# A change to a kernel

A Trainium2 kernel in raw Bass. Each change is traced through the code before it is run; then its result is given, and at the end why.

## The inputs

From the reference program:

~~~python
D_MODEL = 2048
BATCH = 1
SEQ = 256
DEPTH = 2
N_MIXERS = 2
N_A_LAYERS = (DEPTH + 1) // 2
N_B_LAYERS = DEPTH // 2
DA_HEAD_DIM = 128
DA_HEADS = D_MODEL // (2 * DA_HEAD_DIM)
SW_HEAD_DIM = 64
SW_HEADS = D_MODEL // SW_HEAD_DIM
SW_KV_HEADS = SW_HEADS // 8
SW_GROUP = SW_HEADS // SW_KV_HEADS
SW_QKV_WIDTH = (SW_HEADS + 2 * SW_KV_HEADS) * SW_HEAD_DIM
WINDOW = 128
Q_BLOCK = 128
D_FF = 4 * D_MODEL
ROPE_THETA = 10000.0
LN_EPS = 1e-5
ALPHA = (2 * DEPTH) ** 0.25
BETA = (8 * DEPTH) ** -0.25
N_MOD = 6
kernel_name = "hybrid_diffattn_swa_sink_deepnorm_adaln"
_drawn_inputs = setup_inputs
def setup_inputs(seed: int = 0) -> dict:
    key = jax.random.key(seed)
    ks = jax.random.split(key, 24)
    f32 = jnp.float32
    def nrm(k, shape, s):
        return jax.random.normal(k, shape, f32) * s
    D = D_MODEL
    return {
        "x": nrm(ks[0], (BATCH, SEQ, D), 1.0),
        "c": nrm(ks[1], (BATCH, D), 1.0),
        "w_ada": nrm(ks[2], (DEPTH, D, N_MOD * D), 0.2 * D ** -0.5),
        "b_ada": nrm(ks[3], (DEPTH, N_MOD * D), 0.02),
        "ln_mix_g": 1.0 + nrm(ks[4], (DEPTH, D), 0.02),
        "ln_mix_b": nrm(ks[5], (DEPTH, D), 0.02),
        "ln_mlp_g": 1.0 + nrm(ks[6], (DEPTH, D), 0.02),
        "ln_mlp_b": nrm(ks[7], (DEPTH, D), 0.02),
        "w_up": nrm(ks[8], (DEPTH, D, D_FF), D ** -0.5),
        "w_down": nrm(ks[9], (DEPTH, D_FF, D), BETA * D_FF ** -0.5),
        "a_w_qkv": nrm(ks[10], (N_A_LAYERS, D, 3 * D), D ** -0.5),
        "a_w_o": nrm(ks[11], (N_A_LAYERS, D, D), BETA * D ** -0.5),
        "a_lambda_q1": nrm(ks[12], (N_A_LAYERS, DA_HEAD_DIM), 0.1),
        "a_lambda_k1": nrm(ks[13], (N_A_LAYERS, DA_HEAD_DIM), 0.1),
        "a_lambda_q2": nrm(ks[14], (N_A_LAYERS, DA_HEAD_DIM), 0.1),
        "a_lambda_k2": nrm(ks[15], (N_A_LAYERS, DA_HEAD_DIM), 0.1),
        "a_subln_g": 1.0 + nrm(ks[16], (N_A_LAYERS, 2 * DA_HEAD_DIM), 0.02),
        "b_w_qkv": nrm(ks[17], (N_B_LAYERS, D, SW_QKV_WIDTH), D ** -0.5),
        "b_b_qkv": nrm(ks[18], (N_B_LAYERS, SW_QKV_WIDTH), 0.02),
        "b_sinks": nrm(ks[19], (N_B_LAYERS, SW_HEADS), 0.5),
        "b_w_o": nrm(ks[20], (N_B_LAYERS, D, D), BETA * D ** -0.5),
        "b_b_o": nrm(ks[21], (N_B_LAYERS, D), 0.02),
    }
def setup_inputs(seed=0):
    import zlib
    import numpy as np
    out = dict(_drawn_inputs(seed))
    spreads = {}
    factors = {'a_lambda_q2': 3.091,
     'a_lambda_k2': 3.1,
     'a_subln_g': 22.42,
     'b_b_qkv': 7.227,
     'b_sinks': 8.0,
     'b_b_o': 3.819}
    for name, (base, spread) in spreads.items():
        noise = np.random.default_rng([zlib.crc32(name.encode()), seed]).standard_normal(out[name].shape)
        drawn = base * np.exp(spread * noise) if base else spread * noise
        out[name] = __import__('jax').numpy.asarray(drawn.astype(out[name].dtype))
    for name, factor in factors.items():
        out[name] = (out[name] * factor).astype(out[name].dtype)
    return out
~~~

## The kernel

This version passes the check below. Parts that the changes do not touch are left out, as marked.

~~~python
import math
from contextlib import ExitStack
import numpy as np
import concourse.bass as bass
from concourse import mybir
F32 = mybir.dt.float32
F32R = mybir.dt.float32r
BF16 = mybir.dt.bfloat16
ALU = mybir.AluOpType
ACT = mybir.ActivationFunctionType
AX_X = mybir.AxisListType.X
ds = bass.ds
P = 128
D = 2048
S = 256
NT = S // P
DEPTH = 2
KT = D // P
NC = 512
NCH = D // NC
SUB = 8
SPLITS = 6
Q = 4
RAW = 5
DFF = 4 * D
QUARTERS = DFF // D
HA, DHA = 8, 128
HB, DHB, KVB = 32, 64, 4
# ... lines 29 to 33 left out
SCALE_B = DHB ** -0.5
ADA_W = 1024
# ... lines 36 to 55 stand in the diff
T0_FIRST = 2
T0_B = T0_FIRST + 16 + 4 * QUARTERS
# ... lines 58 to 64 stand in the diff
MLP_ADA = {1: [5], 2: [1, 5], 4: [1, 3, 5, 7], 5: [0, 1, 3, 5, 7], 6: [0, 1, 3, 5, 6, 7]}
ADA_A = {0: [], 2: [4, 5], 4: [1, 3, 5, 7], 5: [0, 1, 2, 5, 6], 6: [0, 1, 2, 4, 6, 7], 7: [0, 1, 2, 4, 5, 6, 7],
# ... lines 67 to 79 left out
def raw_place(b, n):
    q, part = raw_order(b)[n]
# ... lines 82 to 96 left out
    def at(self, plus=0, times=1, over=1):
        return ((self.n // over) + plus) * times
# ... lines 99 to 101 left out
        self.ada = Count()
        self.t0 = Count()
        self.t1 = Count()
# ... lines 105 to 111 left out
def trunk(nc, x_in, c_in, w_ada, b_ada, ln_mix_g, ln_mix_b, ln_mlp_g, ln_mlp_b, w_up, w_down,
          a_w_qkv, a_w_o, a_lambda_q1, a_lambda_k1, a_lambda_q2, a_lambda_k2, a_subln_g,
          b_w_qkv, b_b_qkv, b_sinks, b_w_o, b_b_o, ident_in, mask_in, rope_a_in, rope_b_in, out):
    with ExitStack() as ctx:
# ... lines 116 to 121 left out
        def sem(name):
            return ctx.enter_context(nc.semaphore(name))
# ... lines 124 to 127 left out
        h_hi = sb("h_hi", [P, KT, S], F32R)
        h_lo = sb("h_lo", [P, KT, S], F32R)
# ... lines 130 to 136 left out
        acc = sb("acc", [P, 2, ADA_W])
        gate = sb("gate", [P, D])
        bc = sb("bc", [P, 2, 2, NC])
        work = sb("work", [P, 3, NT, NC])
        ident = sb("ident", [P, P])
        ones = sb("ones", [P, P])
# ... lines 143 to 148 left out
        cvec = sb("cvec", [P, P])
        zeros = sb("zeros", [P, 8])
        lnvec = sb("lnvec", [P, 4, DEPTH, KT])
        bvec = sb("bvec", [P, DEPTH * 6 * KT])
        mod = sb("mod", [P, 8 * KT])
        s1 = sb("s1", [P, KT])
# ... lines 155 to 161 left out
        sink = sb("sink", [P, HB])
        small = sb("small", [P, 2, 8, 4])
# ... lines 164 to 173 stand in the diff
        k_a = flat[:, 1024:2048].rearrange("p (k s) -> p k s", s=S)
        v_a = flat[:, 2048:3072].rearrange("p (t n) -> p t n", t=NT)
# ... lines 176 to 190 left out
        pair = ctx.enter_context(nc.psum_tensor("pair", [P, 2, NT, NC], F32))
        turn = ctx.enter_context(nc.psum_tensor("turn", [P, 2, 2 * NC], F32))
# ... lines 193 to 202 left out
        T = [turn[:, 0].rearrange("p (k s) -> p k s", s=S), turn[:, 1].rearrange("p (k s) -> p k s", s=S)]
# ... lines 204 to 209 left out
        pre_arrived = [sem(f"pre_arrived{i}") for i in range(PRE_SLOTS)]
        ada_added = sem("ada_added")
        piece_taken = sem("piece_taken")
        x_turned = sem("x_turned")
        x_taken = sem("x_taken")
# ... lines 215 to 217 left out
        first_ready = sem("first_ready")
        zeroed = sem("zeroed")
        t_full = [sem("t0_full"), sem("t1_full")]
        t_free = [sem("t0_free"), sem("t1_free")]
        roped = sem("roped")
        f_ready = sem("f_ready")
        h_hi_ready = sem("h_hi_ready")
# ... lines 225 to 238 left out
        cleared = sem("cleared")
        vec_in = sem("vec_in")
        silu_e = sem("silu_e")
        lam_in = sem("lam_in")
        silu_ready = sem("silu_ready")
        x_loaded = sem("x_loaded")
        x_affine = sem("x_affine")
        stored = sem("stored")
        slots = {}
        for name in ("s0", "s1", "a0", "a1", "pv", "ot"):
            slots[name] = (sem(name + "_full"), sem(name + "_free"))
# ... lines 250 to 265 left out
        def chunk(tile):
            return tile.rearrange("p t n -> p (t n)").rearrange("p (k s) -> p k s", s=S)
        def wait(eng, s, value):
            if not (isinstance(value, int) and value <= 0):
                eng.wait_ge(s, value)
        def span(start, n):
            return slice(start, start + n)
        def w_rows(w, row, col):
            return w[span(row, 4 * P), span(col, NC)].rearrange("(k p) n -> p k n", p=P)
# ... lines 275 to 279 left out
        def _(sp):
            st = State()
            def load_ada(src):
                a = st.ada
                if a.n >= PRE + ADA_SLOTS:
                    sp.wait_ge(ada_added, a.at(1))
                sp.dma_start(ada_w[:, a.n % ADA_SLOTS], src).then_inc(ada_arrived[a.n % ADA_SLOTS], 16)
                a.n += 1
            def load_pre(n):
                a = st.ada
                for a.n in range(a.n, a.n + n):
                    old = a.n - PRE_SLOTS
                    if old in PE_PIECES:
# ... lines 293 to 303 stand in the diff
                    sp.wait_ge(used, raw_used(quarter - RAW))
# ... lines 305 to 312 stand in the diff
                    load_raw(Q * b.n + q, src(q))
                    for n in ada:
# ... lines 315 to 317 left out
            def half_stream(layer, part, half):
                k = iter(range(KT))
                return lambda: ada_src(layer, part, half, next(k))
# ... lines 321 to 328 stand in the diff
            for i, v in enumerate((ln_mix_g, ln_mix_b, ln_mlp_g, ln_mlp_b)):
                sp.dma_start(R[32 * i:32 * i + 32, 0, P:2 * P],
                             v.rearrange("l (k p) -> (l k) p", p=P)).then_inc(vec_in, 16)
# ... lines 332 to 356 stand in the diff
            st.block.n += 2
            def qkv_a(col):
                return lambda q: w_rows(a_w_qkv[0], q * 4 * P, col)
            for i in range(2, 12):
                load_block(qkv_a(i % 3 * D + i // 3 * NC), ADA_A[PIECES_A[i]], of_a)
            def paired(w, i):
                def src(q):
# ... lines 364 to 370 left out
            def mlp(layer):
# ... lines 372 to 377 left out
                parts = [(1, 0), (1, 1), (1, 3), (1, 4), (0, 5)] if layer == 0 else [(1, 5)]
                tiles = iter([ada_src(l, part, half, kt) for l, part in parts for half in range(2) for kt in range(KT)])
# ... lines 380 to 403 left out
        def _(act):
# ... lines 405 to 432 left out
                def run():
                    act.wait_ge(t_full[0], st.t0.at(1))
                    wait(act, f_ready, st.up.at())
                    act.activation(SQ.rearrange("p t n -> p (t n)"), turn[:, 0], ACT.Square)
                    act.activation(f_hi[:, 4 * j:4 * j + 4], T[0], ACT.Square).then_inc(t_free[0], 1)
                    st.t0.n += 1
                    st.up.n += 1
                return run
            def turned_half(dst, t, scale):
                def run():
                    act.wait_ge(t_full[0], st.t0.at(1))
                    act.activation(dst[:, :, t * P:(t + 1) * P], T_a, ACT.Copy, scale=scale).then_inc(t_free[0], 1)
                    st.t0.n += 1
                return run
            def turned_pair(dst, b, t, scale):
                def run():
                    act.wait_ge(t_full[0], st.t0.at(1))
                    act.activation(dst[:, :, t * P:(t + 1) * P],
                                   pair[:, (b + 1) % 2, t].rearrange("p (k s) -> p k s", s=P), ACT.Copy,
                                   scale=scale).then_inc(t_free[0], 1)
                    st.t0.n += 1
                return run
            def k_turned(t):
                def run():
                    wait(act, y_clear, 2)
                    act.wait_ge(t_full[0], st.t0.at(1))
                    src = pair[:, 0, t].rearrange("p (k s) -> p k s", s=P)
                    for a in range(2):
                        rows = slice(a * DHB, (a + 1) * DHB)
                        last = act.activation(k_b[rows, a, :, t * P:(t + 1) * P], src[rows], ACT.Copy)
                    last.then_inc(t_free[0], 1)
                    st.t0.n += 1
                return run
            def v_place():
                act.wait_ge(vb_ready, 1)
                v = R_b[:, :, 256:512].rearrange("p t (g e) -> p t g e", g=KVB)
                for e in (0, DHB):
                    act.activation(v_b[:, 0:2, :, e:e + DHB], v, ACT.Copy)
                    last = act.activation(v_b[:, 2, :, e:e + DHB], v[:, 0], ACT.Copy, scale=not_first[:, 0:1])
# ... lines 472 to 475 left out
            def load_bc(slot, *rows):
                wait(act, bc_free[slot], st.bc[slot])
                for i, (row, n) in enumerate(rows):
                    dst = bc[:, slot].rearrange("p a n -> p (a n)")[:, NC * i:NC * i + n]
# ... lines 480 to 484 left out
            def load_last_rows():
                act.wait_ge(ada_added, ADA_SLOTS + 12 * 2 * KT)
# ... lines 487 to 490 left out
            ln_rows = {}
            def load_affine(j):
# ... lines 493 to 504 stand in the diff
            def norm(site, base):
                def xn_chunk(c):
                    xn(*CHUNKS[c])
                def scale(c):
                    j = CHUNKS[c][1]
                    act.wait_ge(chunk_turned, 8 * (site - 1) + c + 1)
                    wait(act, h_ready, base + c - 3)
                    for i in range(4):
                        k = 4 * j + i
                        ins = act.activation(scaled(c)[:, i], bank(c)[:, i], ACT.Identity,
                                             bias=s2[:, k:k + 1], scale=s1[:, k:k + 1])
                    ins.then_inc(chunk_scaled, 1)
# ... lines 517 to 551 left out
            act.wait_ge(t_full[0], 1)
            act.activation(cvec[:], turn[:, 0, 0:P], ACT.Copy).then_inc(t_free[0], 1)
            act.wait_ge(t_full[0], 2)
            act.activation(lnvec[:].rearrange("p a l k -> p (a l k)"), turn[:, 0, P:2 * P], ACT.Copy)
            act.activation(bvec[:].rearrange("p (l k) -> p l k", l=DEPTH), turn[:, 0, 2 * P:4 * P].rearrange("p (l k) -> p l k", l=DEPTH)[:, :, 0:6 * KT],
                           ACT.Copy).then_inc(t_free[0], 1)
# ... lines 558 to 572 stand in the diff
                    act.wait_ge(nb_ready, u + 1)
                    wait(act, a_ready, u)
                    for h in range(2):
                        last = act.activation(p_a[:, h, 0:nk], scores_a[:, h * 2 * P:h * 2 * P + nk], ACT.Exp,
                                              bias=small[:, u % 2, 1, h:h + 1], scale=1.0,
                                              accum_out=small[:, u % 2, 2, h:h + 1])
                    last.then_inc(slots["s0"][1], 1)
                def turned(u):
                    n = (u % 2 + 1) * P
                    act.wait_ge(slots["a0"][0], u + 1)
                    wait(act, slots["pv"][0], u)
                    act.activation(at_a[:, 0:n], turned_a[:, 0:n], ACT.Copy).then_inc(slots["a0"][1], 1)
# ... lines 585 to 698 left out
        def _(dve):
            st = State()
            def link(ins):
                st.steps += 1
                ins.then_inc(step, 1)
                dve.wait_ge(step, st.steps)
            def split_lo(n):
                b = st.block
                slot, k = raw_place(b.n, n)
                dve.wait_ge(hi_ready, b.at(0, SUB) + n + 1)
                dve.tensor_tensor(w_lo[:, slot, k:k + 2], raw[:, slot, k:k + 2],
                                  w_hi[:, (b.n * SUB + n) % SPLITS].bitcast(F32), ALU.subtract).then_inc(lo_ready, 1)
            def pre_tile():
                n = st.ada.n
# ... lines 713 to 731 stand in the diff
                kt, half = a.n % KT, (a.n // KT) % 2
                src = ada_w[:, a.n % ADA_SLOTS]
                dve.wait_ge(ada_arrived[a.n % ADA_SLOTS], a.at(1 - PRE // ADA_SLOTS, 16, over=ADA_SLOTS))
                if kt == 0:
                    ins = dve.tensor_scalar(acc[:, half], src, cvec[:, 0:1], None, ALU.mult)
                else:
                    dve.wait_ge(ada_added, a.at(ADA_SLOTS))
                    ins = dve.scalar_tensor_tensor(acc[:, half], src, cvec[:, kt:kt + 1],
# ... lines 740 to 756 stand in the diff
            def gate_part(half, k):
                def run():
                    if k == 0:
                        bc_wait(half, 1)
                    dve.wait_ge(t_full[1], st.t1.at(1))
                    dve.scalar_tensor_tensor(gate[:, half * ADA_W + k * NC:half * ADA_W + (k + 1) * NC],
                                             turn[:, 0, 0:NC], 1.0, bc[:, half, k], ALU.add,
                                             ALU.add).then_inc(t_free[1], 1)
                    st.t1.n += 1
                    if k == 1:
                        dve.wait_ge(t_free[1], st.t1.at())
                        dve.sem_inc(bc_free[half], 1)
                return run
            def gate_out(half, slot=None):
                def run():
                    sl = half if slot is None else slot
                    bc_wait(sl, 1)
                    dve.wait_ge(t_full[1], st.t1.at(1))
                    dve.scalar_tensor_tensor(gate[:, half * ADA_W:(half + 1) * ADA_W], turn[:, 1], 1.0,
                                             bc[:, sl].rearrange("p a n -> p (a n)"),
                                             ALU.add, ALU.add).then_inc(t_free[1], 1)
                    st.t1.n += 1
                    dve.wait_ge(t_free[1], st.t1.at())
                    dve.sem_inc(bc_free[sl], 1)
# ... lines 781 to 807 left out
                def run():
                    dve.wait_ge(t_free[0], st.t0.at(1))
                    dve.tensor_tensor(f_lo[:, 4 * i:4 * i + 4], chunk(SQ), f_hi[:, 4 * i:4 * i + 4].bitcast(F32),
                                      ALU.subtract).then_inc(f_ready, 1)
                    st.t0.n += 1
                return run
            def down_add(j):
                def run(b, pp):
                    block_done(b)
                    dve.wait_ge(evacuated, b - 5)
                    dve.tensor_tensor(cols(y, j), pair[:, pp], cols(y, j), ALU.add).then_inc(evacuated, 1)
# ... lines 819 to 825 left out
                def run(b, pp):
                    down_add(j)(b, pp)
                    dve.wait_ge(evacuated, b + 3)
                    link(dve.tensor_tensor(cols(y, j), cols(y, j), over_t(gate[:, j * NC:(j + 1) * NC]), ALU.mult))
                    dve.wait_ge(x_affine, st.affine)
                    residual(j)
                return run
            def out_a(j, done=None):
                def run(b, pp):
                    if done:
                        dve.wait_ge(used, done + SPLITS)
                    else:
                        block_done(b)
                    dve.tensor_tensor(cols(y, j), pair[:, pp], over_t(gate[:, j * NC:(j + 1) * NC]),
                                      ALU.mult).then_inc(evacuated, 1)
                    dve.wait_ge(evacuated, b + 3)
                    residual(j)
# ... lines 843 to 862 left out
                def run(b, pp):
                    out_b_first(j)(b, pp)
                    out_b_second(j)
                return run
            J = NCH - 1
# ... lines 868 to 936 left out
            def rope_straight(n):
                half = DHB // 2
                src = R_b[:, :, 0:n * DHB].rearrange("p t (h e) -> p t h e", e=half)
                link(dve.tensor_tensor(src, src, tab(rope_b, 0, 2 * n, half), ALU.mult))
            def rope_q(i):
# ... lines 942 to 946 left out
                def second():
                    rope_straight(8)
                    dve.tensor_tensor(R_b, R_b, SQ_b, ALU.add).then_inc(roped, 1)
                return first, second
            def rope_k(b, pp):
# ... lines 952 to 955 left out
                for a in range(2):
                    ins = dve.tensor_tensor(kk[:, :, :, a],
# ... lines 958 to 984 stand in the diff
                dve.wait_ge(t_free[1], st.t1.at())
                scale, shift = mod[:, (k + 1) * KT:(k + 2) * KT], mod[:, k * KT:(k + 1) * KT]
                link(dve.scalar_tensor_tensor(s1[:], scale, 1.0, lnvec[:, g, layer], ALU.add, ALU.mult))
                link(dve.scalar_tensor_tensor(s2[:], scale, 1.0, lnvec[:, g + 1, layer], ALU.add, ALU.mult))
                link(dve.tensor_tensor(s2[:], s2[:], shift, ALU.add))
            def norm(site, layer, g):
                def split_chunk(c):
# ... lines 992 to 995 left out
                    dve.tensor_tensor(h_lo[at], scaled(c), h_hi[at].bitcast(F32), ALU.subtract).then_inc(h_ready, 1)
# ... lines 997 to 1016 left out
                def run():
                    bc_wait(j % 2, 2)
                    link(dve.tensor_tensor(cols(x, j), cols(x, j), over_t(bc[:, j % 2, 0]), ALU.mult))
                    dve.tensor_tensor(cols(x, j), cols(x, j), over_t(bc[:, j % 2, 1]), ALU.add).then_inc(x_affine, 1)
                    st.affine += 1
                    dve.wait_ge(x_affine, st.affine)
                    dve.sem_inc(bc_free[j % 2], 1)
# ... lines 1024 to 1046 left out
            def constants():
                dve.wait_ge(loads, 16 * 3)
                dve.wait_ge(ident_arrived, 16)
                dve.tensor_scalar(not_first[:], ident[:, 0:1], -1.0, 1.0, ALU.mult, ALU.add)
                dve.tensor_copy(mask[:], mask32[:])
                link(dve.tensor_copy(ident16[:], ident[:]))
            def lambdas():
# ... lines 1054 to 1056 left out
                link(dve.tensor_scalar(gsub[:], cvec[:, 32:34], 1.0 - LAM_INIT, None, ALU.mult))
            def tiles(n):
                for _ in range(n):
                    pre_tile()
# ... lines 1061 to 1104 stand in the diff
                    dve.wait_ge(slots["s0"][0], u + 1)
                    dve.tensor_reduce(small[:, u % 2, 1, 0:2], scores_a.rearrange("p (h k) -> p h k", h=2)[:, :, 0:nk],
                                      AX_X, ALU.max, negate=True).then_inc(nb_ready, 1)
                def combine(u):
# ... lines 1109 to 1111 left out
                    wait(dve, slots["a0"][0], u)
                    wait(dve, orstd_ready, u - 1)
# ... lines 1114 to 1119 left out
                def lo(u):
                    j, qt = u // 2, u % 2
                    dve.wait_ge(oh_ready, u + 1)
                    for e in range(2):
                        at = (slice(None), 2 * j + e, slice(qt * P, (qt + 1) * P))
                        ins = dve.scalar_tensor_tensor(f_lo[at], turned_a[:, e * P:(e + 1) * P], gsub[:, e:e + 1],
# ... lines 1126 to 1144 left out
            def mlp(layer, site, g):
                norm(site, layer, g)
                block_(n0=READY)
                dve.wait_ge(y_clear, (1, 3)[layer])
                halves = (10, 2)[layer]
                for b in range(8 * QUARTERS - 1):
                    it, i = b // 8, b % 8
                    last = it == QUARTERS - 1
                    k = mlp_sum(b, halves)
# ... lines 1154 to 1160 stand in the diff
                        hooks[7] = affine(site, b)
                    block_(before=(down_last if last else down_add)(i - 4) if i >= 4 else None,
                           later=up_lo(i) if i < 4 else None, ada=mlp_pieces(b, halves), hooks=hooks)
# ... lines 1164 to 1218 left out
            def link(ins):
                st.steps += 1
                ins.then_inc(pstep, 1)
                pool.wait_ge(pstep, st.steps)
# ... lines 1223 to 1252 left out
        def _(pe):
            st = State()
            tcount = (st.t0, st.t1)
            def turn_tile(i, src):
# ... lines 1257 to 1260 left out
                mm.then_inc(t_full[i], 1)
                tcount[i].n += 1
            def mod_sum(at=1):
                pe.wait_ge(ada_added, st.ada.at(KT + ADA_SLOTS))
                wait(pe, t_free[1], st.t1.at())
                if at == 0:
                    pe.wait_ge(t_free[0], st.t0.at())
                half = (st.ada.n // KT) % 2
                for k in range(8):
                    mm = pe.matmul(turn[:, at, k:k + 1], acc[:, half, k * P:(k + 1) * P], ones[:, 0:1],
                                   start=True, stop=True)
# ... lines 1272 to 1277 stand in the diff
                half = (st.ada.n // KT) % 2
                for k in range(2):
                    mm = pe.matmul(turn[:, 1, k * NC:(k + 1) * NC], ones[:], acc[:, half, k * NC:(k + 1) * NC],
                                   start=True, stop=True)
                mm.then_inc(t_full[1], 1)
                st.ada.n += KT
                st.t1.n += 1
            def gate_half(half, k):
                def run():
                    pe.wait_ge(ada_added, st.ada.at(KT + ADA_SLOTS))
                    pe.wait_ge(t_free[1], st.t1.at())
                    pe.wait_ge(t_free[0], st.t0.at())
                    pe.matmul(turn[:, 0, 0:NC], ones[:], acc[:, half, k * NC:(k + 1) * NC],
                              start=True, stop=True).then_inc(t_full[1], 1)
                    st.t1.n += 1
                    if k == 1:
                        st.ada.n += KT
# ... lines 1295 to 1299 left out
                def run():
                    is_ready()
                    b = st.block.n
                    pe.wait_ge(evacuated, b + 2)
                    for k in range(4):
                        mm = pe.transpose(pair[:, (b + 1) % 2, t, k * P:(k + 1) * P], src[:, t, k * P:(k + 1) * P],
                                          ident[:])
                    mm.then_inc(t_full[0], 1)
                    st.t0.n += 1
                return run
            def turn_half(t):
                def run():
                    pe.wait_ge(roped, st.rope.at(1))
                    pe.wait_ge(t_free[0], st.t0.at())
                    pe.wait_ge(t_free[1], st.t1.at())
                    for k in range(4):
                        mm = pe.transpose(T_a[:, k], RR[:, t, k * P:(k + 1) * P], ident[:])
                    mm.then_inc(t_full[0], 1)
                    st.t0.n += 1
                    if t == 1:
                        st.rope.n += 1
# ... lines 1321 to 1403 left out
            def h_needs(base, per_subtile=None):
                if per_subtile:
                    return {n: (lambda n=n: pe.wait_ge(h_ready, base + per_subtile * (n + 1))) for n in range(SUB)}
# ... lines 1407 to 1413 stand in the diff
                                          x[:, t, (4 * j + k) * P:(4 * j + k + 1) * P], ident[:])
                mm.then_inc(x_turned, 1)
            def sum_at(i, k):
# ... lines 1417 to 1446 stand in the diff
                    for t in range(NT):
                        o, at = pair[:, j, t], slice(t * P, (t + 1) * P)
                        pe.matmul(o, h_hi[:, kt, at], w[:, k], start=kt == 0, stop=False)
                        pe.matmul(o, h_hi[:, kt, at], wl[:, k], start=False, stop=False)
# ... lines 1451 to 1454 left out
            pe.wait_ge(silu_ready, 1)
            pe.transpose(turn[:, 0, 0:P], R[:, 0, 0:P], ident[:]).then_inc(t_full[0], 1)
# ... lines 1457 to 1514 stand in the diff
                def scores(u):
                    qt = u % 2
                    nk = (qt + 1) * P
                    pe.wait_ge(t_free[0], st.t0.at())
                    wait(pe, slots["s0"][1], u)
# ... lines 1520 to 1600 left out
            def mlp(layer, site, base):
                block_first(site, base)
                halves = (10, 2)[layer]
                def one(i, hooks, last=False):
                    if i < 4:
                        hooks[1] = turn_up_count
                    if last and i == 6:
                        block_tail(f_hi, f_lo, site=(2, None)[layer])
                    elif 3 <= i < 7:
                        block_(f_hi, f_lo, hooks, {0: f_needs, 6: f_needs} if i == 3 else None)
                    else:
# ... lines 1612 to 1618 stand in the diff
            def attend_b(g):
                def scores(u):
                    i, k, rows, qt, q = unit_b(u)
                    x, nk = scores_b[qt], (qt + 1) * P
                    pe.wait_ge(t_free[0], st.t0.at())
                    wait(pe, slots[f"s{qt}"][1], S_BASE[qt] + u // 2)
# ... lines 1625 to 1676 left out
    before = np.where((i[None, :] > i[:, None]) | (i[None, :] == 0), f(0), f(MASKED))
# ... lines 1678 to 1682 left out
    return dict(ident=np.eye(P, dtype=f), mask=np.concatenate([before, diagonal, np.zeros((P, 1))], 1).astype(f),
                rope_a=rope(DHA), rope_b=rope(DHB))
# ... lines 1685 to 1700 left out
~~~

## The check

Each version is built for the chip and then run in the instruction-level simulator with its race detector on. The run must end, and the outputs must be finite and agree with the reference within bounds. A version can fail by a data race, a semaphore race, a deadlock, NaN or inf, wrong values, a read of memory that it has not written, or a refusal by the build. The simulator fills memory that was never written with NaN and refuses most reads of bytes that still belong to an earlier tile.

## Change 1, to the kernel above

~~~diff
--- before.py
+++ after.py
@@ -36,20 +36,10 @@
 ADA_SLOTS = 4
 PRE = 4 * KT
 PRE_SLOTS = 12
-X_TAKEN = (0, 1, 2, 4)
-PRE_STREAMS = [(0, 0, 8), (1, 0, 8), (0, 8, 4), (1, 8, 4), (0, 12, 4), (1, 12, 4)]
-PE_PIECES = [1, 4, 7, 10, 17, 20, 23, 26, 34, 37, 41, 44, 50, 53, 57, 60]
+PE_PIECES = [1, 4, 7, 10, 17, 20, 23, 26, 33, 36, 39, 42, 49, 52, 55, 58]
 BY_PE = len(PE_PIECES)
-def pre_piece(n):
-    if n < 2 * KT:
-        return n // KT, [n % KT]
-    return 2 + (n - 2 * KT) // 8, [2 * (n % 8), 2 * (n % 8) + 1]
-def pre_last(i):
-    return [KT - 1, 2 * KT - 1, 2 * KT + 7, 2 * KT + 15, 2 * KT + 23, 2 * KT + 31][i]
 def pre_subtile(s):
-    if s < 8:
-        return s // 4, s % 4
-    return (s - 8) // 2 % 2, 4 + 2 * ((s - 8) // 4) + s % 2
+    return s // 2 % 2, 2 * (s // 4) + s % 2
 def pe_pieces(n):
     return sum(p < n for p in PE_PIECES)
 MASKED = -1e30
@@ -58,7 +48,6 @@
 CHUNKS = [(0, 0), (0, 1), (1, 0), (1, 1), (0, 2), (1, 2), (0, 3), (1, 3)]
 HALF = 4
 TAIL = 2
-FIRST_SPLITS = 6
 FIRST_ADA = [6, 7]
 MOD = {(0, "a"): 0, (0, "m"): 2, (1, "a"): 4, (1, "m"): 6}
 MLP_BLOCKS = 28
@@ -164,10 +153,6 @@
         gsub = sb("gsub", [P, 2])
         R, RR, SQ = work[:, 0], work[:, 1], work[:, 2]
         flat = y.rearrange("p t d -> p (t d)")
-        def pre_acc(i):
-            return acc[:, i % 2, i // 4 * NC:i // 4 * NC + PRE_STREAMS[i][2] * P]
-        def pre_view(n):
-            return ada_pre(n % PRE_SLOTS).rearrange("p (k n) -> p k n", k=len(pre_piece(n)[1]))
         def ada_pre(slot):
             return ada_f[:, slot] if slot < 8 else flat[:, (slot - 8) * ADA_W:(slot - 7) * ADA_W]
         q_a = flat[:, 0:1024].rearrange("p (k s) -> p k s", s=S)
@@ -293,11 +278,10 @@
                         sp.wait_ge(piece_taken, pe_pieces(old) + 1)
                     elif old >= 0:
                         sp.wait_ge(ada_added, ADA_SLOTS + BY_PE + old + 1 - pe_pieces(old))
-                    i, kts = pre_piece(a.n)
-                    part, k0, n_k = PRE_STREAMS[i]
-                    src = w_ada[0, span(kts[0] * P, len(kts) * P), span(part * D + k0 * P, n_k * P)]
-                    sp.dma_start(pre_view(a.n), src.rearrange("(k p) n -> p k n", p=P)).then_inc(
-                        pre_arrived[a.n % PRE_SLOTS], 16)
+                    i, kt = a.n // KT, a.n % KT
+                    src = w_ada[0, span(kt * P, P), 0:2 * D].rearrange("p (a n) -> p a n", a=2)[:, :, span(i * NC, NC)]
+                    sp.dma_start(ada_pre(a.n % PRE_SLOTS).rearrange("p (a n) -> p a n", a=2),
+                                 src).then_inc(pre_arrived[a.n % PRE_SLOTS], 16)
                 a.n += 1
             def load_raw(quarter, src):
                 if quarter >= RAW:
@@ -305,8 +289,7 @@
                 slot = quarter % RAW
                 sp.dma_start(raw[:, slot], src).then_inc(raw_arrived[slot], 16)
             def load_half(v, q):
-                j, r = (q % 2, 2 + q // 2) if v else (q // 2, q % 2)
-                load_raw(Q * v + q, w_rows(a_w_qkv[0], r * 4 * P, j * D))
+                load_raw(Q * v + q, w_rows(a_w_qkv[0], (2 * v + q // 2) * 4 * P, q % 2 * D))
             def load_block(src, ada=(), ada_of=None):
                 b = st.block
                 for q in range(Q):
@@ -321,8 +304,8 @@
             tiles_a = iter([ada_src(0, part, half, kt) for part in (2, 3, 4) for half in range(2) for kt in range(KT)])
             def of_a():
                 return next(tiles_a)
-            def load_x(half):
-                cols = span(half * ADA_W, ADA_W)
+            def load_x(j):
+                cols = span(j * NC, NC)
                 sp.dma_start(x[:, :, cols], x_in.rearrange("o (t p) d -> p (o t) d", p=P)[:, :, cols]).then_inc(x_loaded, 16)
             load_pre(PRE_SLOTS)
             sp.wait_ge(cleared, 2)
@@ -332,25 +315,29 @@
             for l in range(DEPTH):
                 sp.dma_start(R[0:96, 0, (2 + l) * P:(3 + l) * P],
                              b_ada[l:l + 1].rearrange("o (k p) -> (o k) p", p=P)).then_inc(vec_in, 16)
-            load_pre(12)
+            load_pre(1)
             load_x(0)
-            load_pre(8)
+            load_pre(3)
             load_half(0, 0)
             load_half(0, 1)
+            load_pre(6)
             load_x(1)
+            load_pre(10)
             load_half(0, 2)
             load_half(0, 3)
-            load_pre(9)
+            load_pre(6)
+            load_x(2)
+            load_pre(10)
             load_half(1, 0)
-            load_pre(3)
             load_half(1, 1)
+            load_pre(6)
+            load_x(3)
             load_pre(4)
             sp.dma_start(mask32[:], mask_in).then_inc(loads, 16)
             sp.dma_start(rope_a[:], rope_a_in.rearrange("(t p) c f -> p t c f", p=P)).then_inc(loads, 16)
             sp.dma_start(rope_b[:], rope_b_in.rearrange("(t p) c f -> p t c f", p=P)).then_inc(loads, 16)
-            load_pre(11)
+            load_pre(6)
             load_half(1, 2)
-            load_pre(5)
             load_half(1, 3)
             for _ in FIRST_ADA:
                 load_ada(of_a())
@@ -493,12 +480,8 @@
                 g, b = ln_rows["now"]
                 return lambda: load_bc(j % 2, (g[j * NC:(j + 1) * NC], NC), (b[j * NC:(j + 1) * NC], NC))
             def first_hi(j):
-                parts = 1 + j // 2
-                n = 4 // parts
-                for i in range(parts):
-                    act.wait_ge(x_taken, X_TAKEN[j] + i + 1)
-                    act.activation(h_hi[:, span(4 * j + i * n, n)], chunk(work[:, 1 + j % 2])[:, span(i * n, n)],
-                                   ACT.Copy).then_inc(h_hi_ready, 1)
+                act.wait_ge(x_taken, j + 1)
+                act.activation(h_hi[:, 4 * j:4 * j + 4], chunk(work[:, 1 + j % 2]), ACT.Copy).then_inc(h_hi_ready, 1)
             def xn(t, j):
                 act.activation(x[:, t, j * NC:(j + 1) * NC], x[:, t, j * NC:(j + 1) * NC], ACT.Identity,
                                bias=nmr[:, t:t + 1], scale=rstd[:, t:t + 1]).then_inc(xn_ready, 1)
@@ -558,15 +541,16 @@
             act.wait_ge(lam_in, 1)
             act.activation(lam[:, 2:4], lam[:, 0:2], ACT.Exp).then_inc(silu_e, 1)
             st.t0.n += T0_FIRST
-            block_(n1=FIRST_SPLITS)
+            block_(n1=1)
             first_hi(0)
+            block_(n0=1, n1=5)
             first_hi(1)
-            block_(n0=FIRST_SPLITS)
-            block_(n1=4)
+            block_(n0=5)
+            block_(n1=1)
             first_hi(2)
-            block_(n0=4, n1=6)
+            block_(n0=1, n1=5)
             first_hi(3)
-            block_(n0=6)
+            block_(n0=5)
             def attend(m):
                 def exps(u):
                     nk = (u % 2 + 1) * P
@@ -713,19 +697,13 @@
                 st.ada.n += 1
                 if n in PE_PIECES:
                     return
-                i, kts = pre_piece(n)
-                dst = pre_acc(i)
+                dst, src = acc[:, n // KT % 2], ada_pre(n % PRE_SLOTS)
                 dve.wait_ge(pre_arrived[n % PRE_SLOTS], 16 * (n // PRE_SLOTS + 1))
-                for k, kt in enumerate(kts):
-                    src = pre_view(n)[:, k]
-                    if kt == 0:
-                        ins = dve.tensor_scalar(dst, src, cvec[:, 0:1], None, ALU.mult)
-                    else:
-                        if k == 0:
-                            dve.wait_ge(ada_added, ADA_SLOTS + BY_PE + n - pe_pieces(n))
-                        ins = dve.scalar_tensor_tensor(dst, src, cvec[:, kt:kt + 1], dst, ALU.mult, ALU.add)
-                    if k < len(kts) - 1:
-                        link(ins)
+                if n % KT == 0:
+                    ins = dve.tensor_scalar(dst, src, cvec[:, 0:1], None, ALU.mult)
+                else:
+                    dve.wait_ge(ada_added, ADA_SLOTS + BY_PE + n - pe_pieces(n))
+                    ins = dve.scalar_tensor_tensor(dst, src, cvec[:, n % KT:n % KT + 1], dst, ALU.mult, ALU.add)
                 ins.then_inc(ada_added, 1)
             def ada_tile():
                 a = st.ada
@@ -740,17 +718,29 @@
                                                    acc[:, half], ALU.mult, ALU.add)
                 ins.then_inc(ada_added, 1)
                 a.n += 1
-            def pre_out(i):
-                part, k0, n = PRE_STREAMS[i]
+            def pre_out(j):
+                at = slice(4 * j, 4 * j + 4)
+                to, bias = (v[:, 0:2 * KT].rearrange("p (a k) -> p a k", a=2)[:, :, at] for v in (mod, bvec))
                 dve.wait_ge(t_full[1], st.t1.at(1))
-                dve.tensor_tensor(mod[:, span(part * KT + k0, n)], turn[:, 1, span(i % 2 * NC, n)],
-                                  bvec[:, span(part * KT + k0, n)], ALU.add).then_inc(t_free[1], 1)
+                dve.tensor_tensor(to, turn[:, 1, span(j % 2 * NC, 8)].rearrange("p (a k) -> p a k", a=2), bias,
+                                  ALU.add).then_inc(t_free[1], 1)
                 st.t1.n += 1
+                dve.wait_ge(t_free[1], st.t1.at())
+                link(dve.tensor_scalar(s1[:, at], mod[:, KT + 4 * j:KT + 4 * j + 4], 1.0, None, ALU.add))
             def mod_out(layer, part, slot, half, at=1):
                 def run():
                     dve.wait_ge(t_full[1], st.t1.at(1))
                     dve.tensor_tensor(mod[:, span(slot * KT + half * 8, 8)], turn[:, at, 0:8],
                                       bvec[:, span(layer * 6 * KT + part * KT + half * 8, 8)],
+                                      ALU.add).then_inc(t_free[1], 1)
+                    st.t1.n += 1
+                return run
+            def mod_turned(layer, part, slot, half):
+                def run():
+                    at = mod[:, span(slot * KT + half * 8, 8)]
+                    dve.wait_ge(t_full[1], st.t1.at(1))
+                    link(dve.tensor_reduce(at, turn[:, 1].rearrange("p (k s) -> p k s", s=P), AX_X, ALU.add))
+                    dve.tensor_tensor(at, at, bvec[:, span(layer * 6 * KT + part * KT + half * 8, 8)],
                                       ALU.add).then_inc(t_free[1], 1)
                     st.t1.n += 1
                 return run
@@ -958,27 +948,19 @@
                                             R_b[:, :, 0:KVB * DHB].rearrange("p t (g e) -> p t g e", g=KVB),
                                             SQ_b[:, :, 0:KVB * DHB].rearrange("p t (g e) -> p t g e", g=KVB), ALU.add)
                 ins.then_inc(kz_ready, 1)
-            def first_scale(k, n):
-                dve.wait_ge(t_free[1], st.t1.at())
-                link(dve.tensor_scalar(s1[:, span(k, n)], mod[:, span(KT + k, n)], 1.0, None, ALU.add))
             def first_u(j):
-                parts = 1 + j // 2
-                shift = mod[:, 0:KT]
-                src = chunk(pair[:, 1]) if j == 1 else T[0]
                 dve.wait_ge(x_turned, j + 1)
                 if j >= 2:
-                    dve.wait_ge(first_ready, X_TAKEN[j - 1])
+                    dve.wait_ge(first_ready, j - 1)
                 for i in range(4):
-                    ins = dve.tensor_scalar(chunk(work[:, 1 + j % 2])[:, i], src[:, i],
-                                            s1[:, 4 * j + i:4 * j + i + 1], shift[:, 4 * j + i:4 * j + i + 1],
+                    k = 4 * j + i
+                    ins = dve.tensor_scalar(chunk(work[:, 1 + j % 2])[:, i], T[0][:, i], s1[:, k:k + 1], mod[:, k:k + 1],
                                             ALU.mult, ALU.add)
-                    if (i + 1) % (4 // parts) == 0:
-                        ins.then_inc(x_taken, 1)
-            def first_lo(j, part=0, parts=1):
-                n = 4 // parts
-                k = span(4 * j + part * n, n)
-                dve.wait_ge(h_hi_ready, X_TAKEN[j] + part + 1)
-                dve.tensor_tensor(h_lo[:, k], chunk(work[:, 1 + j % 2])[:, span(part * n, n)], h_hi[:, k].bitcast(F32),
+                ins.then_inc(x_taken, 1)
+            def first_lo(j):
+                k = slice(4 * j, 4 * j + 4)
+                dve.wait_ge(h_hi_ready, j + 1)
+                dve.tensor_tensor(h_lo[:, k], chunk(work[:, 1 + j % 2]), h_hi[:, k].bitcast(F32),
                                   ALU.subtract).then_inc(first_ready, 1)
             def coefficients(site, layer, g):
                 k = 2 * site
@@ -1061,44 +1043,34 @@
             tiles(16)
             dve.wait_ge(t_free[0], T0_FIRST)
             st.t0.n += T0_FIRST
+            pre_out(0)
+            first_u(0)
             lambda_dots()
-            tiles(5)
-            pre_out(0)
+            block_(n1=1)
+            first_lo(0)
+            block_(n0=1, n1=4)
+            tiles(8)
             lambdas()
-            tiles(11)
+            tiles(8)
             pre_out(1)
-            first_scale(0, 8)
-            first_u(0)
             first_u(1)
-            first_lo(0)
-            block_(n1=2)
+            block_(n0=4, n1=5)
             first_lo(1)
-            block_(n0=2, n1=FIRST_SPLITS)
-            tiles(6)
-            block_(n0=FIRST_SPLITS, n1=7)
-            tiles(3)
+            block_(n0=5)
+            tiles(16)
             pre_out(2)
-            block_(n0=7)
+            first_u(2)
+            block_(n1=1)
+            first_lo(2)
+            block_(n0=1, n1=4)
+            tiles(12)
+            constants()
             tiles(4)
-            constants()
-            block_(n1=4)
-            tiles(3)
             pre_out(3)
-            first_scale(8, 4)
-            first_u(2)
-            first_lo(2, 0, 2)
-            first_lo(2, 1, 2)
-            tiles(10)
-            pre_out(4)
-            tiles(4)
-            block_(n0=4, n1=6)
-            tiles(2)
-            pre_out(5)
-            first_scale(12, 4)
             first_u(3)
-            first_lo(3, 0, 2)
-            first_lo(3, 1, 2)
-            block_(n0=6, ada=FIRST_ADA, hooks={7: lambda: rope_qk(0, 0, SUB + 6)})
+            block_(n0=4, n1=5)
+            first_lo(3)
+            block_(n0=5, ada=FIRST_ADA, hooks={7: lambda: rope_qk(0, 0, SUB + 6)})
             def attend(m):
                 def row_max(u):
                     nk = (u % 2 + 1) * P
@@ -1154,7 +1126,7 @@
                     hooks = {}
                     if k is not None:
                         hooks[6] = (gate_out(k % 2) if k >= halves - 2 else
-                                    mod_out(1, (0, 1, 3, 4)[k // 2], 4 + k // 2, k % 2))
+                                    mod_turned(1, (0, 1, 3, 4)[k // 2], 4 + k // 2, k % 2))
                     if last and i == 6:
                         hooks[5] = known_mlp
                     if b < NCH:
@@ -1272,6 +1244,15 @@
                 mm.then_inc(t_full[1], 1)
                 st.ada.n += KT
                 st.t1.n += 1
+            def mod_turn():
+                pe.wait_ge(ada_added, st.ada.at(KT + ADA_SLOTS))
+                wait(pe, t_free[1], st.t1.at())
+                half = (st.ada.n // KT) % 2
+                for k in range(8):
+                    mm = pe.transpose(turn[:, 1, k * P:(k + 1) * P], acc[:, half, k * P:(k + 1) * P], ident[:])
+                mm.then_inc(t_full[1], 1)
+                st.ada.n += KT
+                st.t1.n += 1
             def gate_sum():
                 pe.wait_ge(ada_added, st.ada.at(KT + ADA_SLOTS))
                 wait(pe, t_free[1], st.t1.at())
@@ -1407,7 +1388,9 @@
                 return {2 * j: (lambda j=j: pe.wait_ge(h_ready, base + j + 1)) for j in range(4)}
             pe.sem_inc(used, SPLITS)
             def first_turn(j):
-                dst = chunk(pair[:, 1]) if j == 1 else T[0]
+                dst = T[0]
+                pe.wait_ge(x_loaded, 16 * (j + 1))
+                wait(pe, x_taken, j)
                 for k in range(4):
                     for t in range(NT):
                         mm = pe.transpose(dst[:, k, t * P:(t + 1) * P],
@@ -1417,30 +1400,28 @@
                 return turn[:, 1, i % 2 * NC + k:i % 2 * NC + k + 1]
             def sum_begin(i):
                 wait(pe, t_free[1], i - 1)
-                n = PRE_STREAMS[i][2]
-                pe.matmul(turn[:, 1, span(i % 2 * NC, n)], ident[:], zeros[:, 0:n], start=True, stop=False)
+                pe.matmul(turn[:, 1, i % 2 * NC:i % 2 * NC + 8], ident[:], zeros[:], start=True, stop=False)
             def sum_piece(n):
-                i, kts = pre_piece(n)
+                i, kt, slot = n // KT, n % KT, n % PRE_SLOTS
                 assert n in PE_PIECES
-                pe.wait_ge(pre_arrived[n % PRE_SLOTS], 16 * (n // PRE_SLOTS + 1))
-                for k, kt in enumerate(kts):
-                    for c in range(PRE_STREAMS[i][2]):
-                        mm = pe.matmul(sum_at(i, c), pre_view(n)[:, k, c * P:(c + 1) * P], cvec[:, kt:kt + 1],
-                                       start=False, stop=False)
+                pe.wait_ge(pre_arrived[slot], 16 * (n // PRE_SLOTS + 1))
+                for k in range(8):
+                    mm = pe.matmul(sum_at(i, k), ada_pre(slot)[:, k * P:(k + 1) * P], cvec[:, kt:kt + 1],
+                                   start=False, stop=False)
                 mm.then_inc(piece_taken, 1)
             def sum_end(i):
-                last = pre_last(i) + 1
-                pe.wait_ge(ada_added, ADA_SLOTS + BY_PE + last - pe_pieces(last))
-                n = PRE_STREAMS[i][2]
-                for c in range(n):
-                    mm = pe.matmul(sum_at(i, c), pre_acc(i)[:, c * P:(c + 1) * P], ones[:, 0:1],
-                                   start=False, stop=c == n - 1)
+                n = KT * (i + 1)
+                pe.wait_ge(ada_added, ADA_SLOTS + BY_PE + n - pe_pieces(n))
+                for c in range(8):
+                    mm = pe.matmul(sum_at(i, c), acc[:, i % 2, c * P:(c + 1) * P], ones[:, 0:1],
+                                   start=False, stop=c == 7)
                 mm.then_inc(t_full[1], 1)
+                st.ada.n += KT
                 st.t1.n += 1
             def half_subtile(s):
                 j, n = pre_subtile(s)
                 pe.wait_ge(lo_ready, SUB + s + 1)
-                pe.wait_ge(first_ready, (1, 1, 2, 2, 3, 4, 5, 6)[n])
+                pe.wait_ge(first_ready, n // 2 + 1)
                 w, wl = weights(s // SUB, s % SUB)
                 for k in range(2):
                     kt = 2 * n + k
@@ -1457,58 +1438,32 @@
             pe.wait_ge(zeroed, 1)
             sum_begin(0)
             pe.wait_ge(t_free[0], 1)
-            for n in (1, 4, 7, 10):
+            for n in (1, 4, 7):
                 sum_piece(n)
             pe.wait_ge(vec_in, 16 * 6)
             for i in range(1, 4):
                 mm = pe.transpose(turn[:, 0, i * P:(i + 1) * P], R[:, 0, i * P:(i + 1) * P], ident[:])
             mm.then_inc(t_full[0], 1)
             st.t0.n += T0_FIRST
+            sum_piece(10)
             pe.wait_ge(pstep, 1)
-            sum_end(0)
-            sum_begin(1)
-            for n in (17, 20, 23, 26):
-                sum_piece(n)
-            pe.wait_ge(x_loaded, 16)
             pe.wait_ge(t_free[0], T0_FIRST)
             first_turn(0)
-            first_turn(1)
-            sum_end(1)
-            sum_begin(2)
-            for s in range(3):
-                half_subtile(s)
-            sum_piece(34)
-            half_subtile(3)
-            sum_piece(37)
-            pe.wait_ge(x_taken, 2)
-            half_subtile(4)
-            pe.wait_ge(x_loaded, 32)
-            first_turn(2)
-            half_subtile(5)
-            sum_end(2)
-            sum_begin(3)
-            sum_piece(41)
-            half_subtile(6)
-            sum_piece(44)
-            half_subtile(7)
-            sum_end(3)
-            sum_begin(4)
-            half_subtile(8)
-            half_subtile(9)
-            pe.wait_ge(x_taken, 4)
-            first_turn(3)
-            sum_piece(50)
-            sum_piece(53)
-            sum_end(4)
-            sum_begin(5)
-            sum_piece(57)
-            sum_piece(60)
-            half_subtile(10)
-            half_subtile(11)
-            sum_end(5)
+            sum_end(0)
+            for j in range(1, 4):
+                sum_begin(j)
+                sum_piece(16 * j + 1)
+                first_turn(j)
+                sum_piece(16 * j + 4)
+                half_subtile(4 * j - 4)
+                half_subtile(4 * j - 3)
+                sum_piece(16 * j + 7)
+                half_subtile(4 * j - 2)
+                half_subtile(4 * j - 1)
+                sum_piece(16 * j + 10)
+                sum_end(j)
             for s in range(12, 16):
                 half_subtile(s)
-            st.ada.n += PRE
             st.block.n += 2
             out_at = []
             def attend(g):
@@ -1612,7 +1567,7 @@
                         block_(h_hi, h_lo, hooks)
                 for b in range(8 * QUARTERS - 1):
                     k = mlp_sum(b, halves)
-                    one(b % 8, {} if k is None else {2: gate_sum if k >= halves - 2 else mod_sum},
+                    one(b % 8, {} if k is None else {2: gate_sum if k >= halves - 2 else mod_turn},
                         last=b // 8 == QUARTERS - 1)
             mlp(0, 1, 20)
             block_first(2, 28)
~~~

### Trace

1. The hunks in order.
- Constants: `PE_PIECES` moves; `pre_subtile` interleaves q and k halves; `X_TAKEN`, `PRE_STREAMS`, `FIRST_SPLITS`, `pre_acc`, `pre_view` go.
- `load_pre`: piece n is row tile `n % 16`, 512 shift and 512 scale columns of chunk `n // 16`.
- `load_half`: new quarter order in `raw`.
- `load_x`: four loads of 512 columns, all on `x_loaded`; SP order changes.
- `first_hi`, ACT order: one `h_hi_ready` per chunk.
- `pre_tile`, `pre_out`: whole `acc[:, i % 2]`; `pre_out` also writes `s1`.
- New `mod_turned` and `mod_turn`: transposes into both banks of `turn[:, 1]`, then a reduce into `mod`.
- `first_u`, `first_lo`, `first_turn`: always `T[0]`; waits on `x_loaded`, `x_taken`, `first_ready`.
- `sum_begin`, `sum_piece`, `sum_end`, `half_subtile`, PE and DVE orders: four streams of 16.

2. Counts. SP `load_pre` sizes: 12+1+3+6+10+6+10+6+4+6 = 64 = `PRE`. DVE tiles: 16+8+8+16+12+4 = 64. PE pieces 16j+1, 4, 7, 10 give 1,4,7,10; 17,20,23,26; 33,36,39,42; 49,52,55,58, equal to `PE_PIECES`. No piece with kt = 0 (0, 16, 32, 48) is a PE piece, so `tensor_scalar` starts each sum. `st.ada.n` gains 4·16 = 64 in `sum_end`, replacing `+= PRE`. `t1` now counts four on both PE (`sum_end`) and DVE (`pre_out`).

3. Slot reuse. Each `pre_arrived[slot]` load waits for the consumer of piece n−12, and that consumer waited for the arrival, so one DMA per slot is in flight. For old = 1 the wait is `piece_taken >= 1`; for old = 46, `pe_pieces(46)` = 12 and the wait is 4+16+47−12 = 55, the starting 20 plus 35 DVE pieces among 0..46. The arithmetic holds.

4. Weights. `load_half(v, q)`: rows block 2v + q//2, columns q%2·D. `pre_subtile(s)`: s = 0..3 gives (0,0),(0,1),(1,0),(1,1); s = 4..7 gives (0,2),(0,3),(1,2),(1,3); s = 15 gives (1,7). Quarter 0 holds q rows kt 0..3 (n = 0,1), quarter 1 k rows kt 0..3, quarter 7 k rows kt 12..15 (n = 6,7). They match if `raw_order` takes two subtiles per quarter in order; those lines are left out. `first_ready >= n//2+1` covers kt 2n, 2n+1 inside chunk n//2.

5. Is `acc` overwritten while `sum_end` reads it? Tile 16 writes `acc[:, 1]`, first use in this prologue. Tile 32 writes `acc[:, 0]` after `pre_out(0)` and `pre_out(1)`, whose `t_full[1]` waits follow `sum_end(0)`. Tile 48 writes `acc[:, 1]` after `pre_out(2)`. Both are closed by `dve.wait_ge(t_full[1], st.t1.at(1))`.

6. PSUM in the sums. Stream i uses bank i%2 of `turn[:, 1]`. `sum_begin(i)` waits `t_free[1] >= i−1`: for i = 2 that is `pre_out(0)`, the previous reader of the same bank; for i = 3, `pre_out(1)`. `sum_begin(1)` writes the other bank while `pre_out(0)` reads. `zeros` is [P, 8], matching eight columns. Columns 0..3 are shift and 4..7 scale, as `to` and `bias` view them with a = 2.

7. `T[0]` reuse. `first_turn(0)` follows `t_free[0] >= T0_FIRST`; `first_turn(j)` waits `x_taken >= j`, raised on the last instruction of `first_u(j−1)`. `first_u(2)` waits `first_ready >= 1` before rewriting `work[:, 1]`; `first_lo(0)` itself waited on `h_hi_ready >= 1`, so the ACT read is done too. `s1` is written under `link` before `first_u` reads it as a pointer scalar.

8. `x_loaded`. Writer: `sp.dma_start(x[:, :, cols], ...).then_inc(x_loaded, 16)`, four times. Waiter: `pe.wait_ge(x_loaded, 16 * (j + 1))`. The Trainium skill, "DMA: Bandwidth & Descriptors", states that with two DMAs in flight on one semaphore, the later one's increments can fill the count before the earlier has landed, and that completion is not first-in first-out per issuing engine. The question is whether SP issues load j+1 only after the wait for load j has passed.

9. The passing order. `load_x(1)` came after pieces up to 31; piece 29 waited only on old = 17, `piece_taken >= 5`, and piece 31 on old = 19, a DVE tile. The PE wait `x_loaded >= 16` came after `sum_piece(26)`. DVE tile 19 lies in `tiles(5)`, before `pre_out(0)`. So the printed lines of the passing code give no chain from that wait to `load_x(1)` through the pieces. What differs is examined for the new order with real numbers.

10. New order, `load_x(1)`. It follows pieces 0..21, so old up to 9. Old = 7 waits `piece_taken >= 3`, from `sum_piece(7)`; old = 9 is a DVE tile in `tiles(16)`. `load_half(0, 0..1)` are quarters 0 and 1, below `RAW`, with no wait. PE reaches `x_loaded >= 16` only after `sum_piece(10)`. Nothing in SP's waits follows that PE wait, nor the completion of `load_x(0)`. The same shape of gap exists as in step 9, so the first pair is unordered in both versions as far as printed lines show.

11. `load_x(2)` follows pieces up to 37, old up to 25. Old = 20 waits `piece_taken >= pe_pieces(20)+1` = 6, from `sum_piece(20)`, which PE issues after `first_turn(1)` and its `x_loaded >= 32`. Ordered. `load_x(3)` follows pieces up to 53, old up to 41; old = 36 waits `piece_taken >= 10`, from `sum_piece(36)` after `first_turn(2)`. Ordered too. Only the wait at 16 can be met by mixed increments, and in the passing code `pe.wait_ge(x_loaded, 16)` had two unordered loads behind it by step 9, unless `load_half` or left-out lines ordered them. Quarters 0 and 1 carry no wait there either. That code passes, so this gap is a hazard whose reporting depends on timing: between the two loads lay ten DMAs before, eleven now (3+2+6), with each x load half as large.

12. Deadlock. PE `sum_piece(17)` needs piece 17, issued after old = 5, early. `first_turn(1)` needs `load_x(1)` (step 10) and `first_u(0)`. `half_subtile(0)` needs DVE split 0 and `first_lo(0)`. DVE `block_(n0=1, n1=4)` precedes `tiles(8)`; its quarters 0 and 1 are issued before piece 16. `sum_piece(23)` needs old = 11, done. `load_half(1, 1)`, quarter 5, waits on `used` for quarter 0, met by `half_subtile(0..1)` in trip j = 1. It follows piece 47 (old 35, in `tiles(16)`). `load_half(1, 2)` follows piece 63 (old 51) and needs quarter 1. `constants()` waits on `loads`, issued after piece 57 (old 45), before `tiles(4)`; tiles 48..59 need old up to 47. `sum_piece(58)` needs old = 46. The split waits in `block_` against `SPLITS` = 6 are left out; ACT reaches split 4 of block 1 (index 12) needing subtile 6 used, which trip j = 2 gives. No cycle appears.

13. `mod_turn` and `mod_turned`. Eight fp32 transposes of [128, 128], each inside a bank, 1024 columns in all. The reduce over s sums the original partitions, the same value as the matmul with `ones`. One PSUM input, output in SBUF, `link` before the add. From one `mod_turn` to the next, `wait(pe, t_free[1], st.t1.at())` holds off the previous reader of both banks, and `t_free[1]` is raised after the linked reduce. The counts equal those of `mod_sum` and `mod_out`.

14. Weighing. Values, counts and banks close. The one open access is `first_turn(0)` reading `x[:, :, 0:512]` under `x_loaded >= 16` while `load_x(1)` may be in flight. No printed line closes it outright, but the passing code has the identical unordered pair, and SP must pass the waits on old = 1..9, whose pieces arrive and are consumed, between the two loads. The forecast leans to a pass, with a semaphore race on `x_loaded` as the main risk.

Verdict before the run: it passes the check (chance of passing: 57 in 100).

### Result

The version failed with a semaphore race.

~~~text
SemaphoreRace: PE (I-8950) waits for semaphore $162 x_loaded >= 16, which can be met by SP (I-112) (incremented it to 16) and also by SP (I-133) (incremented it to 32): on hardware the wait may pass after either.
~~~

## Trying a fix

Step 10 found it: the wait is `first_turn(0)`'s `pe.wait_ge(x_loaded, 16 * (j + 1))`, I-112 is `load_x(0)`, which counts to 16, and I-133 is `load_x(1)`, which counts to 32. Each x load must be issued only after its predecessor's full count.

~~~diff
--- before.py
+++ after.py
@@ -306,4 +306,5 @@
                 return next(tiles_a)
             def load_x(j):
+                wait(sp, x_loaded, 16 * j)
                 cols = span(j * NC, NC)
                 sp.dma_start(x[:, :, cols], x_in.rearrange("o (t p) d -> p (o t) d", p=P)[:, :, cols]).then_inc(x_loaded, 16)
~~~

SP now sees 16 on `x_loaded` before it issues `load_x(1)`, so that load's increments follow all those the PE wait counts. The waits at 32 and 48 do the same for the later loads and repeat the order step 11 found. Each new wait needs only an earlier DMA, so no cycle arises and totals stay 64. The remaining risk is a hidden fault in left-out lines, such as the scratch of the moved `lambda_dots()`. Chance of passing: 85 in 100.

The patched version passed the check.

The pass confirms that the wait before `load_x(1)` closes the reported race; no chip ran the patched version. The patch cures it, but SP cannot issue later DMAs until `load_x(0)` has landed. "Each x load must be issued only after its predecessor's full count" is too strong: here a waiter that has already seen the full count of a DMA that SP issued later, on the same engines, is covered as well. The `lambda_dots()` risk was a guess at left-out lines.

## Why change 1 failed

The Trainium skill, "DMA: Bandwidth & Descriptors", gives the rule: each engine adds its own +1, so a later DMA's increments can fill a count early, and the transposes could read stale `x` on a chip. Before the change, PE first ran `sum_piece(26)`, whose piece followed `load_x(0)`; both DMAs have 128 partitions outermost and so use all 16 engines, and by that page the full count of piece 26 implies `load_x(0)` had landed. That the checker credits this is likely, not shown.

The trace in hindsight. Step 8 asked only whether SP issues the next load after the wait, which is too narrow, since a full count that PE has already seen can also close the gap. Step 10 found the unordered pair, then excused it: "The same shape of gap exists as in step 9". Step 9 searched only SP's waits for a chain to `load_x(1)`. It noted that the PE wait "came after `sum_piece(26)`" but never asked when piece 26 was issued: in `load_pre(8)`, pieces 24..31, after `load_x(0)`. In the new order PE waits on pieces 1, 4, 7 and 10, all issued before `load_x(0)`, so that cover is gone. Step 14's "identical unordered pair" is therefore false, and step 11's "reporting depends on timing" was assumed with no support. Step 14 also leaned on the waits for old = 1..9, which say nothing about `load_x(0)`; the patched version adds the wait that does. The counts recheck: 64 pieces, 55 for old = 46, `piece_taken` at 6 and 10, ten and eleven DMAs between the loads.

To carry over. When a change reorders DMAs that share a semaphore, check each wait below the final count: either the next DMA is issued only after that wait or after the full count of the DMAs it counts, or the waiter has already seen the full count of a DMA that the same issuing engine issued after those, where all of them are on one queue and use all 16 engines. Before calling an open gap the same as in the passing code, check each kind of cover there.
